# A change to a kernel

A Trainium2 kernel in Tile. Each change is traced through the code before it is run; then its result is given, and at the end why.

## The inputs

From the reference program:

~~~python
D_MODEL = 1024
BATCH = 1
SEQ = 1024
DEPTH = 1
DEC_BATCH = 8
DEC_SEQ = 1
PAST_LEN = 8192
PAGE_SIZE = 128
BRANCH_W = D_MODEL // 2
N_BRANCH = 3
CONV_W = 3
CONV_GROUPS = 8
CHUNK = 128
SGU_HEADS = 8
SGU_HEAD_DIM = BRANCH_W // SGU_HEADS
POOL_WINDOWS = (2, 4, 8, 16)
POOL_GROUPS = len(POOL_WINDOWS)
POOL_GROUP_DIM = BRANCH_W // POOL_GROUPS
POOL_BUF = max(POOL_WINDOWS) - 1
EPS = 1e-6
IN_SIZES = (BRANCH_W, BRANCH_W, BRANCH_W, BRANCH_W,
            BRANCH_W, BRANCH_W, BRANCH_W,
            BRANCH_W, BRANCH_W,
            D_MODEL, D_MODEL, D_MODEL)
IN_COLS = sum(IN_SIZES)
IN_SPLITS = [int(s) for s in np.cumsum(IN_SIZES)[:-1]]
kernel_name = 'hybrid_conv_sgu_pool_decoder_step'
_first_inputs = setup_inputs
_narrow_inputs = setup_inputs
~~~

The reference program's inputs, by name, type and shape:

~~~text
x_prompt: float32 [1, 1024, 1024]
x_sample: float32 [8, 1, 1024]
c_prompt: float32 [1, 1024]
c_sample: float32 [8, 1024]
state_conv: float32 [1, 8, 2, 512]
state_pool: float32 [1, 8, 15, 512]
w_ada: float32 [1, 1024, 3072]
b_ada: float32 [1, 3072]
norm_g: float32 [1, 1024]
w_in: float32 [1, 1024, 7680]
conv_w: float32 [1, 3, 512]
conv_b: float32 [1, 512]
lnv_g: float32 [1, 512]
lnv_b: float32 [1, 512]
sgu_w: float32 [1, 8, 128, 128]
sgu_b: float32 [1, 8, 128]
pool_w: float32 [1, 4, 128, 128]
pool_b: float32 [1, 512]
pool_scale: float32 [1, 512]
w_branch: float32 [1, 3, 512, 1024]
w_out: float32 [1, 1024, 1024]
final_g: float32 [1024]
~~~

## The kernel

This version passes the check below.

~~~python
from contextlib import ExitStack
import numpy as np
import concourse.bass as bass
import concourse.tile as tile
from concourse import mybir
from concourse._compat import with_exitstack
from concourse.masks import make_identity
F32 = mybir.dt.float32
F32R = mybir.dt.float32r
AF = mybir.ActivationFunctionType
ALU = mybir.AluOpType
AX = mybir.AxisListType
P = 128
D = 1024
W = 512
SEQ = 1024
NS = 8
T = SEQ + NS
CN = 344
NC = T // CN
KD = D // P
KW = W // P
NH = 8
EPS = 1e-6
SLOT = 1040
NSLOT = 47
NG1 = 6
EARLY = 2
HP, HS = SEQ // 2, NS // 2
H = HP + HS
HC = H // 2
GC = ((0, HP, 4), (HP, HP, 4), (SEQ, NS, 1))
NB = 6
BS = H // NB
ORDER = (0, 4, 1, 5, 2, 6, 3, 7)
OUTER = (4, 5, 6, 7, 2, 3)
REST = (0, 1)
OC = ((128, 388, 4), (644, 388, 4), (0, 256, 2))
OE = 128
WIN = (2, 4, 8, 16)
def f32(ap):
    return ap.bitcast(F32)
@with_exitstack
def hybrid_step_kernel(ctx: ExitStack, tc: tile.TileContext, ins, outs):
    nc = tc.nc
    ctx.enter_context(tc.manual_schedule())
    cp = ctx.enter_context(tc.tile_pool(name="const", bufs=1))
    sp = ctx.enter_context(tc.tile_pool(name="slots", bufs=NSLOT))
    sm = ctx.enter_context(tc.tile_pool(name="small", bufs=2))
    pp = ctx.enter_context(tc.tile_pool(name="psum", bufs=8, space=bass.MemoryType.PSUM))
    dp = ctx.enter_context(tc.tile_pool(name="spill", bufs=1, space=bass.MemoryType.DRAM))
    def S(name, cols=SLOT, dt=F32, rows=P):
        return sp.tile([rows, cols], dt, tag="T", name=name)
    def S3(name, a, b, dt=F32):
        return sp.tile([P, a, b], dt, tag="T", name=name)
    def DR(name):
        return dp.tile([P, T], F32, tag=name, name=name)
    def halves(ap):
        return ap.rearrange("p (h t) -> p h t", h=2)
    def samples(ap):
        return halves(ap)[:, :, HP:H]
    def by_half(ap):
        return ap.rearrange("p (h t) -> p h t", h=2)
    def PS(name):
        return pp.tile([P, 512], F32, tag="ps", name=name)
    V, A_, G_, PE, Q = nc.vector, nc.scalar, nc.gpsimd, nc.tensor, nc.sync
    def split(src, hi, lo):
        A_.activation(hi, src, AF.Copy)
        V.tensor_tensor(lo, src, f32(hi), ALU.subtract)
    def newton(r, v, q):
        V.tensor_tensor(q, r, r, ALU.mult)
        V.scalar_tensor_tensor(q, q, -0.5, v, ALU.mult, ALU.mult)
        V.scalar_tensor_tensor(r, q, 1.5, r, ALU.add, ALU.mult)
    def chunk(c):
        return slice(c * CN, (c + 1) * CN)
    pk = cp.tile([P, 8 * 9 + 24 + 16], F32, name="pk")
    Q.dma_start(pk, ins["pk"])
    cT = pk[:, 0:72].rearrange("p (k j) -> p k j", k=KD)
    b_ada = pk[:, 72:96]
    norm_g = pk[:, 96:104]
    final_g = pk[:, 104:112]
    ones = cp.tile([P, P], F32, name="ones")
    V.memset(ones, 1.0)
    eps = cp.tile([P, 1], F32, name="eps")
    G_.memset(eps, EPS)
    ident = cp.tile([P, P], F32, name="ident")
    make_identity(nc, ident)
    sel = cp.tile([P, NS], F32, name="sel")
    V.tensor_reduce(sel, ident.rearrange("p (g j) -> p j g", g=4)[:, 0:NS, :], axis=AX.X, op=ALU.add)
    invc = cp.tile([P, 16], F32, name="invc")
    for t in range(16):
        G_.memset(invc[:, t : t + 1], 1.0 / (t + 1))
    sc = cp.tile([P, KD, 32], F32, name="sc")
    V.memset(sc, 0.0)
    warm = cp.tile([P, 1], F32, name="warm")
    A_.activation(warm, ones[:, 0:1], AF.Silu)
    A_.activation(sc[:, :, 0:9], cT, AF.Silu)
    A_.activation(warm, ones[:, 0:1], AF.Sqrt)
    b1 = cp.tile([P, KD], F32, name="b1")
    V.tensor_scalar_add(b1, b_ada[:, 8:16], 1.0)
    Ac = cp.tile([P, KD, 9], F32, name="Ac")
    Sc = cp.tile([P, KD, 9], F32, name="Sc")
    gt = cp.tile([P, KD, 9], F32, name="gt")
    hs = cp.tile([P, KD, 32], F32, name="hs")
    G_.memset(hs, 0.0)
    hhi = [S(f"hhi{k}", T, F32R) for k in range(KD)]
    hlo = [S(f"hlo{k}", T, F32R) for k in range(KD)]
    xh = {}
    xsm = cp.tile([P, KD, NS], F32, name="xsm")
    def cols_of(hf):
        return slice(H * hf, H * hf + H)
    def load_x(k):
        xh[k] = S(f"x{k}", T)
        for hf in range(2):
            Q.dma_start(xh[k][:, H * hf : H * hf + HP], ins[f"xT{hf}"][:, k, :])
        G_.tensor_copy(samples(xh[k]), xsm[:, k, :].rearrange("p (h t) -> p h t", h=2))
    def load_ada(k):
        t = [S3(f"ada{k}_{h}", 4, 256) for h in range(2)]
        for h in range(2):
            Q.dma_start(t[h], ins["ada"][k, :, 4 * h : 4 * h + 4, :])
        return t
    bv = {}
    NV = SEQ // P
    def load_wbv(i):
        k = ORDER[i]
        if i % 2 == 0:
            bv["pair"] = S3(f"bvr{i}", 2, W)
        bv["raw", k] = bv["pair"][:, i % 2, :]
        Q.dma_start(bv["raw", k], ins["wbv"][:, k, :])
    def split_wbv(i):
        k = ORDER[i]
        w = bv["w", k] = S3(f"bvw{k}", 2, W, F32R)
        A_.activation(w[:, 0, :], bv["raw", k], AF.Copy)
        return lambda: V.tensor_tensor(w[:, 1, :], bv["raw", k], f32(w[:, 0, :]), ALU.subtract)
    def row_sums(ps, sq, n, nb, start, stop):
        bs = n // nb
        for b in range(nb):
            PE.matmul(ps[:bs, b : b + 1], lhsT=sq[:, b * bs : (b + 1) * bs], rhs=ones[:, 0:1], start=start and b == 0,
                      stop=stop, skip_group_check=True)
    def sum_squares():
        ps = [PS(f"ss{hf}") for hf in range(2)]
        sq = {}
        for i, k in enumerate(ORDER):
            sq[i] = S(f"sq{k}", T)
            if i < KD - 1:
                A_.activation(sq[i], xh[k], AF.Square)
                if 0 < i < KD - 2:
                    V.tensor_tensor(sq[i], sq[i], sq.pop(i - 1), ALU.add)
                warm_up(6)
        for hf in (1, 0):
            A_.activation(sq[i][:, cols_of(hf)], xh[k][:, cols_of(hf)], AF.Square)
        for hf in (1, 0):
            c = cols_of(hf)
            V.tensor_tensor(sq[i - 1][:, c], sq[i - 1][:, c], sq[i - 2][:, c], ALU.add)
            V.tensor_tensor(sq[i][:, c], sq[i][:, c], sq[i - 1][:, c], ALU.add)
            row_sums(ps[hf], sq[i][:, c], H, NB, True, True)
        return ps
    def rsqrt_mean(name, ps, n, nb):
        bs = n // nb
        v, r, q = (sm.tile([P, 8], F32, tag=f"rm{i}", name=f"rm{i}{name}")[:bs, :nb] for i in range(3))
        V.tensor_scalar(v, ps[:bs, :nb], 1.0 / D, EPS, ALU.mult, ALU.add)
        A_.activation(r, ps[:bs, :nb], AF.Sqrt, scale=1.0 / D, bias=eps[:bs])
        V.reciprocal(r, r)
        newton(r, v, q)
        dg = S(f"dg{name}", n)
        V.tensor_tensor(dg[:bs].rearrange("p (b t) -> p b t", b=nb),
                        ident[:bs, :bs].rearrange("p (o t) -> p o t", o=1).to_broadcast([bs, nb, bs]),
                        r.rearrange("p (b o) -> p b o", o=1).to_broadcast([bs, nb, bs]), ALU.mult)
        return dg
    def spread(name, dg, n, nb):
        bs = n // nb
        ps = PS(f"sp{name}")
        PE.matmul(ps[:, :n], lhsT=ones[:bs, :], rhs=dg[:bs, :n], start=True, stop=True)
        return ps[:, :n]
    rs_ = {"B": S("rB", T)}
    def rstd_all(hf, dg):
        return [spread(f"x{hf}{s}", dg[:, s * HC : (s + 1) * HC], HC, NB // 2) for s in range(2)]
    def rstd_keep(hf, ps):
        for s in range(2):
            A_.activation(rs_["B"][:, H * hf + HC * s : H * hf + HC * s + HC], ps[s], AF.Copy)
    def h_norm_first(k, hf, ps):
        for s in range(2):
            c = slice(H * hf + HC * s, H * hf + HC * s + HC)
            V.tensor_tensor(xh[k][:, c], xh[k][:, c], ps[s], ALU.mult)
    def h_norm(k, c):
        V.tensor_tensor(xh[k][:, c], xh[k][:, c], rs_["B"][:, c], ALU.mult)
    def h_mod(k, h0, h1):
        x = halves(xh[k])[:, h0:h1, :]
        a, b, s = x[:, :, 0:HP], x[:, :, HP:H], slice(1 + HS * h0, 1 + HS * h1)
        sam = lambda t: t.rearrange("p (h t) -> p h t", t=HS)
        A_.activation(a, a, AF.Identity, scale=Ac[:, k, 0:1], bias=Sc[:, k, 0:1])
        G_.tensor_tensor(b, b, sam(Ac[:, k, s]), ALU.mult)
        G_.tensor_tensor(b, b, sam(Sc[:, k, s]), ALU.add)
        G_.tensor_copy(sam(hs[:, k, HS * h0 : HS * h1]), b)
        A_.activation(halves(hhi[k])[:, h0:h1, :], x, AF.Copy)
    def h_lo(k, h0, h1):
        c = slice(H * h0, H * h1)
        V.tensor_tensor(hlo[k][:, c], xh[k][:, c], f32(hhi[k][:, c]), ALU.subtract)
    def ada_mm(k, t):
        ps = PS(f"pada{k}")
        for r in range(2):
            for g in range(4):
                kk = 4 * r + g
                PE.matmul(ps[32 * g : 32 * g + 32, :256], lhsT=sc[:, kk, :], rhs=t[r][:, g, :],
                          start=r == 0, stop=r == 1)
        sb = sm.tile([P, 256], F32, tag="adap", name=f"adap{k}")
        A_.activation(sb, ps[:, :256], AF.Copy)
        return sb, ps[:, 256:512]
    def ada_tr(k, sb, ps):
        for h in range(2):
            PE.transpose(ps[:, h * P : (h + 1) * P], sb[:, h * P : (h + 1) * P], ident)
        s = sm.tile([P, 2, 9], F32, tag="adas", name=f"adas{k}")
        V.tensor_reduce(s, ps.rearrange("p (h g j) -> p h j g", h=2, g=4)[:, :, 0:9, :],
                        axis=AX.X, op=ALU.add)
        V.tensor_scalar(Sc[:, k, :], s[:, 0, :], b_ada[:, k : k + 1], None, ALU.add)
        V.tensor_scalar(Ac[:, k, :], s[:, 1, :], b1[:, k : k + 1], norm_g[:, k : k + 1], ALU.add, ALU.mult)
    def warm_up(n):
        ps = PS("warm") if n else None
        for i in range(n):
            PE.matmul(ps[:, :P], lhsT=ones, rhs=ones, start=True, stop=True)
    tt = {}
    def t_steps(k):
        a, b = xh[k], xh[k + 4]
        def first():
            if k % 2 == 0:
                tt["f", k // 2] = S3(f"t1f{k}", 2, H)
            G_.tensor_tensor(tt["f", k // 2][:, k % 2, :], a[:, H:], a[:, :H], ALU.subtract)
            G_.tensor_tensor(b[:, H:], b[:, H:], a[:, H:], ALU.subtract)
        def hi(n, t):
            tt[n, k] = S3(f"t{n}_{k}", 2, H, F32R)
            A_.activation(tt[n, k][:, 0, :], t, AF.Copy)
        def lo(n, t):
            V.tensor_tensor(tt[n, k][:, 1, :], t, f32(tt[n, k][:, 0, :]), ALU.subtract)
        t3, t2, t4 = b[:, H:], a[:, :H], b[:, :H]
        def second():
            V.tensor_tensor(t2, t3, a[:, :H], ALU.add)
            hi(3, t3)
            hi(2, t2)
        def third():
            V.tensor_tensor(t4, t4, t2, ALU.subtract)
            hi(4, t4)
        def fourth():
            lo(4, t4)
            del xh[k], xh[k + 4]
        return [first, second, lambda: lo(3, t3), third, lambda: lo(2, t2), fourth]
    def t1_split():
        for k in range(KW):
            split(tt["f", k // 2][:, k % 2, :], hhi[k][:, H:], hlo[k][:, H:])
        del tt["f", 0], tt["f", 1]
    vacc = {}
    def v_mm(i, k, start, stop):
        c0 = i * P + HS * (i >= NV // 2)
        w, lh, ll = bv["w", k], hhi[k][:, c0 : c0 + P], hlo[k][:, c0 : c0 + P]
        PE.matmul(vacc[i], lhsT=lh, rhs=w[:, 0, :], start=start, stop=False)
        PE.matmul(vacc[i], lhsT=lh, rhs=w[:, 1, :], start=False, stop=False)
        PE.matmul(vacc[i], lhsT=ll, rhs=w[:, 0, :], start=False, stop=stop)
    warm_up(13)
    Q.dma_start(xsm, ins["xT2"])
    for k in ORDER:
        load_x(k)
    ada = {}
    for i in range(3):
        load_wbv(i)
        ada[i] = load_ada(ORDER[i])
    every = slice(0, T)
    ss = sum_squares()
    dg = {1: rsqrt_mean("x1", ss[1], H, NB)}
    w_lo = {0: split_wbv(0)}
    dg[0] = rsqrt_mean("x0", ss[0], H, NB)
    sb = {0: ada_mm(ORDER[0], ada.pop(0))}
    w_lo.pop(0)()
    sp_ = {1: rstd_all(1, dg[1])}
    h_norm_first(ORDER[0], 1, sp_[1])
    ada_tr(ORDER[0], *sb.pop(0))
    sp_[0] = rstd_all(0, dg[0])
    h_mod(ORDER[0], 1, 2)
    h_norm_first(ORDER[0], 0, sp_[0])
    rstd_keep(1, sp_.pop(1))
    h_mod(ORDER[0], 0, 1)
    rstd_keep(0, sp_.pop(0))
    h_lo(ORDER[0], 1, 2)
    h_lo(ORDER[0], 0, 1)
    h_norm(ORDER[1], every)
    sb[1] = ada_mm(ORDER[1], ada.pop(1))
    w_lo[1] = split_wbv(1)
    for i in OUTER:
        vacc[i] = PS(f"v{i}")
    t_todo = []
    def t_next(n):
        for f in t_todo[:n]:
            f()
        del t_todo[:n]
    for i in range(KD):
        k = ORDER[i]
        if i + 2 < KD:
            ada[i + 2] = load_ada(ORDER[i + 2])
            load_wbv(i + 2)
        if i % 2:
            t_todo += t_steps(ORDER[i - 1])
        if i == 0:
            for j in OUTER[:3]:
                v_mm(j, k, True, False)
        if i + 1 < KD:
            n = ORDER[i + 1]
            ada_tr(n, *sb.pop(i + 1))
            h_mod(n, 0, 2)
            w_lo.pop(i + 1)()
        if i:
            for j in OUTER[:3]:
                v_mm(j, k, False, i == KD - 1)
        if i + 2 < KD:
            sb[i + 2] = ada_mm(ORDER[i + 2], ada.pop(i + 2))
            w_lo[i + 2] = split_wbv(i + 2)
            h_norm(ORDER[i + 2], every)
        t_next(1 if i + 2 < KD else 2)
        if i + 1 < KD:
            h_lo(n, 0, 2)
        for j in OUTER[3:]:
            v_mm(j, k, i == 0, i == KD - 1)
        t_next(1)
    del rs_["B"], bv["pair"]
    dg = ss = None
    t_next(2)
    jobs = []
    behind = []
    class Job:
        def __init__(self, dma=None, split=None, mm=None, post=None, dur=0.0, ahead=(34.0, 23.0)):
            self.dma, self.split, self.mm, self.post = dma, split, mm, post
            self.dur, self.ahead = dur, ahead
            jobs.append(self)
    def later(cost, f):
        behind.append((cost, f))
    def do_behind(room=None):
        while behind and (room is None or room > 0):
            cost, f = behind.pop(0)
            f()
            if room is not None:
                room -= cost
    def wjob(name, src, parts, kk, rhs, post, share=None, idx=0, ahead=(34.0, 23.0)):
        st = share if share is not None else {}
        def dma():
            if "raw" in st:
                return
            st["raw"] = S(f"{name}r", parts * kk * P)
            Q.dma_start(st["raw"], src)
        def spl():
            if "hi" in st:
                return
            st["hi"] = S(f"{name}h", parts * kk * P, F32R)
            st["lo"] = S(f"{name}l", parts * kk * P, F32R)
            split(st["raw"], st["hi"], st["lo"])
        def mm():
            rhi, rlo = rhs()
            ps = [PS(f"{name}{idx}p{c}") for c in range(NC)]
            for k in range(kk):
                f = slice((idx * kk + k) * P, (idx * kk + k + 1) * P)
                for c in range(NC):
                    PE.matmul(ps[c][:, :CN], lhsT=st["hi"][:, f], rhs=rhi[k][:, chunk(c)], start=k == 0, stop=False)
                for c in range(NC):
                    PE.matmul(ps[c][:, :CN], lhsT=st["hi"][:, f], rhs=rlo[k][:, chunk(c)], start=False, stop=False)
                for c in range(NC):
                    PE.matmul(ps[c][:, :CN], lhsT=st["lo"][:, f], rhs=rhi[k][:, chunk(c)], start=False,
                              stop=k == kk - 1)
            st["ps", idx] = [p[:, :CN] for p in ps]
        Job(dma, spl, mm, lambda: post(st["ps", idx]), dur=kk * NC * 3 * 0.157, ahead=ahead)
    y_d = {(br, j): DR(f"yd{br}_{j}") for br in range(3) for j in range(KW)}
    sig_d = {(br, m): DR(f"sd{br}_{m}") for br in range(3) for m in range(KD)}
    def finish_y(y, br, j):
        Q.dma_start(y_d[br, j], y)
    def b_block(n, k, cols):
        if n in ("B11", "T1"):
            c = slice(cols.start + H * (n == "T1"), cols.stop + H * (n == "T1"))
            return hhi[k][:, c], hlo[k][:, c]
        if n in ("B21", "B22"):
            c = slice(cols.start + H * (n == "B22"), cols.stop + H * (n == "B22"))
            return hhi[k + KW][:, c], hlo[k + KW][:, c]
        return tt[n, k][:, 0, cols], tt[n, k][:, 1, cols]
    def pair_jobs(name, n1, n2, post, o1=None, after=None, early_b21=False):
        st = {}
        cs = [slice(i * HC, (i + 1) * HC) for i in range(2)]
        def dma():
            for x, n in (("a", n1), ("b", n2)):
                st[x] = S(f"{name}{x}", KD * P)
                if n >= 0:
                    Q.dma_start(st[x], ins["win"][n])
                else:
                    Q.dma_start(st[x].rearrange("p (k f) -> p k f", k=KD),
                                ins["w1"][:, :, (-n - 1) * P : -n * P].rearrange("k p f -> p k f"))
        def spl(blk, src):
            def f():
                a, b = st["a"], st["b"]
                if blk == "T1":
                    s = st["s"] = S3(f"{name}s", 2, W)
                    V.tensor_tensor(s[:, 0, :], b[:, :W], b[:, W:], ALU.add)
                    V.tensor_tensor(s[:, 1, :], s[:, 0, :], a[:, :W], ALU.subtract)
                if blk == 3:
                    V.tensor_tensor(b[:, :W], a[:, :W], b[:, :W], ALU.subtract)
                if blk == "B22":
                    V.tensor_tensor(a[:, W:], a[:, W:], st["s"][:, 1, :], ALU.subtract)
                w = st["w", blk] = S3(f"{name}w{blk}", 2, W, F32R)
                split(src(), w[:, 0, :], w[:, 1, :])
            return f
        def mm(bank, blk, start, stop):
            def f():
                w = st["w", blk]
                for s in range(2):
                    if start:
                        st[bank, s] = PS(f"{name}{bank}{s}")
                    o = st[bank, s][:, :HC]
                    for k in range(KW):
                        bh, bl = b_block(blk, k, cs[s])
                        f_ = slice(k * P, (k + 1) * P)
                        PE.matmul(o, lhsT=w[:, 0, f_], rhs=bh, start=start and k == 0, stop=False,
                                  skip_group_check=True)
                        PE.matmul(o, lhsT=w[:, 0, f_], rhs=bl, start=False, stop=False, skip_group_check=True)
                        PE.matmul(o, lhsT=w[:, 1, f_], rhs=bh, start=False, stop=stop and k == KW - 1,
                                  skip_group_check=True)
                del st["w", blk]
            return f
        def snap(bank, to):
            def f():
                st[to] = S(f"{name}{to}", H)
                for s in range(2):
                    A_.activation(st[to][:, cs[s]], st[bank, s][:, :HC], AF.Copy)
            return f
        def first(half, bank, other):
            def f():
                if "O1" not in st and o1 is None:
                    st["O1"] = S(f"{name}o1", T)
                for s in range(2):
                    ps, x = st[bank, s][:, :HC], st[other][:, cs[s]]
                    if o1 is None:
                        V.tensor_tensor(st["O1"][:, half * H + s * HC : half * H + (s + 1) * HC], ps, x, ALU.add)
                    else:
                        o1(half, s, ps, x)
                    del st[bank, s]
                del st[other]
            return f
        def second():
            st["O2"] = S(f"{name}o2", T)
            for s in range(2):
                V.tensor_tensor(st["O2"][:, H + s * HC : H + (s + 1) * HC], st["B1", s][:, :HC], st["p5"][:, cs[s]],
                                ALU.add)
            del st["p5"]
        def last():
            post(st.pop("O1", None), st.pop("O2"), [st.pop(("B1", s))[:, :HC] for s in range(2)])
            st.clear()
        a = lambda h: (lambda: st["a"][:, h * W : (h + 1) * W])
        b = lambda h: (lambda: st["b"][:, h * W : (h + 1) * W])
        sm_ = lambda h: (lambda: st["s"][:, h, :])
        steps = [
            (a(0), "B1", "B11", True, False, snap("B1", "p1")),
            (sm_(0), "B5", "T1", True, False, snap("B5", "p5")),
            (sm_(1), "B1", 2, False, False, snap("B1", "u2")),
            (a(1), "B2", "B21", True, True, first(0, "B2", "p1")),
            (b(0), "B1", 3, False, False, second),
            (a(1), "B5", "B22", False, True, first(1, "B5", "u2")),
            (b(1), "B1", 4, False, True, last),
        ]
        if early_b21:
            steps.insert(1, steps.pop(3))
        for i, (src, bank, blk, start, stop, do) in enumerate(steps):
            Job(dma if i == 0 else None, spl(blk, src), mm(bank, blk, start, stop), do, dur=2.85,
                ahead=(24.0, 12.0 if early_b21 and i == 0 else 6.0))
            if after and i in after:
                after[i]()
    vstat = cp.tile([P, NV + 1, 2], F32, name="vstat")
    def bv_dma2():
        bv["g"] = S3("lnv", 2, W)
        Q.dma_start(bv["g"][:, 0, :], ins["lnv_g"].partition_broadcast(P))
        Q.dma_start(bv["g"][:, 1, :], ins["lnv_b"].partition_broadcast(P))
        bv["ws"] = S3("ws", NH, P)
        Q.dma_start(bv["ws"], ins["wsT"])
        G_.affine_select(out=bv["ws"], in_=bv["ws"], pattern=[[0, NH], [1, P]], compare_op=ALU.is_ge,
                         fill=0.0, base=0, channel_multiplier=-1)
        bv["bias2"] = S3("sgub", 8, P)
        bv["bias"] = bv["bias2"][:, 0:4, :]
        bv["col"] = cp.tile([P, 2, KW], F32, name="lnvc")
        for i, x in enumerate(("lnv_g", "lnv_b")):
            Q.dma_start(bv["col"][:, i, :], ins[x].rearrange("(g p) -> p g", p=P))
        bv["w00"] = cp.tile([P, 4], F32, name="w00")
        for e in range(2):
            rows = slice(64 * e, 64 * e + 64)
            Q.dma_start(bv["bias"][rows], ins["sgu_b"].rearrange("(g e) t -> e g t", e=2)[e].partition_broadcast(64))
            Q.dma_start(bv["w00"][rows], ins["w00"][e].partition_broadcast(64))
    stat = []
    def v_keep(i):
        if ("v", i // 2) not in bv:
            bv["v", i // 2] = S3(f"v{i // 2}", 2, W)
        A_.activation(bv["v", i // 2][:, i % 2, :], vacc.pop(i), AF.Gelu_apprx_tanh)
        if i in REST:
            for j in range(NV):
                if ("v", j // 2) in bv and j not in stat:
                    stat.append(j)
                    later(1.3, lambda j=j: v_stat(j, bv["v", j // 2][:, j % 2, :], P))
    def rest_job():
        def mm():
            for i in REST:
                vacc[i] = PS(f"v{i}")
            for k in ORDER:
                for i in REST:
                    v_mm(i, k, k == ORDER[0], k == ORDER[-1])
                del bv["w", k]
        def post():
            for i in REST:
                v_keep(i)
            later(0.6, v_scale)
            for j in range(NV):
                later(1.3, lambda j=j: v_norm_t(j))
        Job(small_dma, None, mm, post, dur=11.2)
    def v_scale():
        rs = bv["rs"] = v_rsqrt(0, NV, P)
        nm = bv["nm"] = sm.tile([P, NV], F32, tag="nm", name="nm")
        V.scalar_tensor_tensor(nm, vstat[:, 0:NV, 0], -1.0, rs, ALU.mult, ALU.mult)
    def after_h():
        for i in OUTER:
            v_keep(i)
        t_next(len(t_todo))
        t1_split()
        bvs_mm()
    def v_stat(i, v, n):
        b6 = sm.tile([P, 6], F32, tag="bn", name=f"bn{i}")
        V.bn_stats(b6[:n], v)
        V.bn_aggr(vstat[:n, i, :], b6[:n])
    def v_rsqrt(i0, m, n):
        va, rs, q = (sm.tile([P, NV], F32, tag=f"vn{j}", name=f"vn{j}_{i0}")[:n, :m] for j in range(3))
        V.tensor_scalar(va, vstat[:n, i0 : i0 + m, 1], EPS, None, ALU.add)
        A_.activation(rs, va, AF.Sqrt)
        V.reciprocal(rs, rs)
        newton(rs, va, q)
        return rs
    def v_norm(i, v, rs, n):
        V.tensor_scalar(v, v, vstat[:n, i, 0:1], rs, ALU.subtract, ALU.mult)
        V.tensor_tensor(v, v, bv["g"][:n, 0, :], ALU.mult)
        V.tensor_tensor(v, v, bv["g"][:n, 1, :], ALU.add)
    def v_norm_t(i):
        v, j = bv["v", i // 2][:, i % 2, :], slice(i, i + 1)
        A_.activation(v, v, AF.Identity, scale=bv["rs"][:, j], bias=bv["nm"][:, j])
        if i == NV - 1:
            vp = S("v_p", W)
            later(0.7, lambda: V.tensor_tensor(vp, v, bv["g"][:, 0, :], ALU.mult))
            def keep():
                V.tensor_tensor(vp, vp, bv["g"][:, 1, :], ALU.add)
                Q.dma_start(outs["v_p"], vp)
            later(0.7, keep)
    def mix_bias():
        ps = PS("rows")
        for g in range(KW):
            for e in range(2):
                PE.matmul(ps[64 * e : 64 * e + 64, g * P : (g + 1) * P], lhsT=ones[:, 0:64], rhs=bv["ws"][:, 2 * g + e, :],
                          start=True, stop=True)
        b = bv["mb"] = bv["bias2"][:, 4:8, :]
        for g in range(KW):
            V.scalar_tensor_tensor(b[:, g, :], ps[:, g * P : (g + 1) * P], bv["col"][:, 1, g : g + 1], bv["bias"][:, g, :],
                                   ALU.mult, ALU.add)
    def bvs_mm():
        ps = PS("bvs")
        for r in range(2):
            for g in range(4):
                kk = 4 * r + g
                PE.matmul(ps[32 * g : 32 * g + 32, :], lhsT=hs[:, kk, :], rhs=bv["raw", kk],
                          start=r == 0, stop=r == 1)
        bv["vv"] = S3("vsamples", 2, W)
        A_.activation(bv["vv"][:, 0, :], ps, AF.Copy)
        for k in range(KD):
            del bv["raw", k]
    def bvs_sum():
        bv["ps"] = PS("bvs2")
        PE.matmul(bv["ps"][:NS], lhsT=sel, rhs=bv["vv"][:, 0, :], start=True, stop=True)
    def bvs_post():
        bv["vs"] = bv["vv"][:NS, 1, :]
        A_.activation(bv["vs"], bv["ps"][:NS], AF.Gelu_apprx_tanh)
        v_stat(NV, bv["vs"], NS)
        v_norm(NV, bv["vs"], v_rsqrt(NV, 1, NS), NS)
        Q.dma_start(outs["v_s"], bv["vs"])
    mix, done = {}, {}
    def sgu_job(g):
        st = {}
        def mm():
            for hf in range(2):
                ps = st[hf] = PS(f"mix{g}_{hf}")
                for c in range(4):
                    ch = 4 * hf + c
                    for e in range(2):
                        v = bv["v", ch // 2][:, ch % 2, g * P + 64 * e : g * P + 64 * e + 64]
                        PE.matmul(ps[64 * e : 64 * e + 64, c * P : (c + 1) * P], lhsT=v,
                                  rhs=bv["ws"][:, 2 * g + e, :], start=True, stop=True)
            st["s"] = PS(f"vsT{g}")
            PE.transpose(st["s"][:, :NS], bv["vs"][:, g * P : (g + 1) * P], ident[:NS, :NS])
        def post():
            m = mix[g] = S(f"mix{g}", T)
            for hf in range(2):
                V.scalar_tensor_tensor(m[:, H * hf : H * hf + HP].rearrange("p (c t) -> p c t", c=4),
                                       st[hf].rearrange("p (c t) -> p c t", c=4), bv["col"][:, 0, g : g + 1],
                                       bv["mb"][:, g : g + 1, :].to_broadcast([P, 4, P]), ALU.mult, ALU.add)
            V.tensor_scalar(samples(m), by_half(st["s"][:, :NS]), bv["w00"][:, g : g + 1], bv["bias"][:, g, 0:1],
                            ALU.mult, ALU.add)
            if g == KW - 1:
                later(0.5, small_copy)
                for x in [x for x in bv if x not in ("col", "w00")]:
                    del bv[x]
        Job(None, None, mm, post, dur=1.9)
    def b_pair(name, n, i, func):
        def post(o0, o1, ps):
            for c in range(2):
                A_.activation(o1[:, c * HC : (c + 1) * HC], ps[c], func)
            A_.activation(o1[:, H:], o1[:, H:], func)
            A_.activation(o0, o0, func)
            for j, o in enumerate((o0, o1)):
                later(1.3, lambda o=o, g=2 * i + j: y_b(g, o))
        return f"{name}{i}", n[0], n[1], post
    def y_b(g, o):
        V.tensor_tensor(mix[g], mix[g], o, ALU.mult)
        done[g] = done.get(g, 0) + 1
        if done[g] == 2:
            finish_y(mix.pop(g), 1, g)
    pk2 = cp.tile([P, 24], F32, name="pk2")
    stc = cp.tile([P, 4, NS, 2], F32, name="stc")
    stp = cp.tile([P, 4, NS, 15], F32, name="stp")
    cnew_p = cp.tile([P, 4, 2], F32, name="cnew_p")
    cnew_s = cp.tile([P, 4, NS, 2], F32, name="cnew_s")
    pnew_p = cp.tile([P, 4, 15], F32, name="pnew_p")
    pnew_s = cp.tile([P, 4, NS, 15], F32, name="pnew_s")
    conv_w = lambda j, t: pk2[:, 3 * j + t : 3 * j + t + 1]
    conv_b = pk2[:, 12:16]
    pool_b = pk2[:, 16:20]
    pool_s = pk2[:, 20:24]
    def small_dma():
        Q.dma_start(pk2, ins["pk2"])
        Q.dma_start(stc, ins["stc"])
        Q.dma_start(stp, ins["stp"])
    def small_copy():
        V.tensor_copy(cnew_s[:, :, :, 0], stc[:, :, :, 1])
        V.tensor_copy(pnew_s[:, :, :, 0:14], stp[:, :, :, 1:15])
    def a_pairs(j, n):
        st = {}
        def conv(z):
            def keep():
                V.tensor_copy(cnew_p[:, j, :], z[:, H + HP - 2 : H + HP])
                V.tensor_copy(cnew_s[:, j, :, 1].rearrange("p (h t) -> p h t", h=2), samples(z))
                st["cv"] = S(f"cv{j}", T)
                V.tensor_scalar(st["cv"], z, conv_w(j, 2), conv_b[:, j : j + 1], ALU.mult, ALU.add)
            def tap(t, s):
                cv = st["cv"]
                zh, ch = halves(z), halves(cv)
                V.scalar_tensor_tensor(ch[:, :, s:HP], zh[:, :, 0 : HP - s], conv_w(j, t), ch[:, :, s:HP], ALU.mult,
                                       ALU.add)
                V.scalar_tensor_tensor(cv[:, H : H + s], z[:, HP - s : HP], conv_w(j, t), cv[:, H : H + s], ALU.mult,
                                       ALU.add)
                V.scalar_tensor_tensor(samples(cv), by_half(stc[:, j, :, t]), conv_w(j, t), samples(cv), ALU.mult,
                                       ALU.add)
            later(1.1, keep)
            later(1.5, lambda: tap(1, 1))
            later(1.5, lambda: tap(0, 2))
        def post_z(ac, ah, ps):
            z = ac
            for i in range(2):
                c = slice(i * HC, (i + 1) * HC)
                V.tensor_tensor(z[:, c], ps[i], ac[:, c], ALU.mult)
            later(0.7, lambda: V.tensor_tensor(z[:, H:], ah[:, H:], z[:, H:], ALU.mult))
            conv(z)
        def post_g(ab, ag, ps):
            for i in range(2):
                A_.activation(ag[:, i * HC : (i + 1) * HC], ps[i], AF.Silu)
            A_.activation(ag[:, H:], ag[:, H:], AF.Silu)
            def gate():
                V.tensor_tensor(ab, ab, st.pop("cv"), ALU.mult)
            def keep():
                V.tensor_tensor(ab, ab, ag, ALU.mult)
                finish_y(ab, 0, j)
                if j == KW - 1:
                    Q.dma_start(outs["conv_p"], cnew_p)
                    Q.dma_start(outs["conv_s"], cnew_s)
            later(1.3, gate)
            later(1.3, keep)
        return (f"az{j}", n, n + 1, post_z), (f"ag{j}", n + 2, n + 3, post_g)
    def c_pair(g, n):
        st = {}
        w = WIN[g]
        def o1(half, s, ps, x):
            if "xc" not in st:
                st["xc"] = S(f"xc{g}")
                G_.memset(st["xc"][:, 0:16], 0.0)
                st["xs"] = sm.tile([P, NS], F32, tag="xs", name=f"xs{g}")
            m = HC - HS * s
            c0 = 16 + HP * half + HC * s
            V.tensor_tensor(st["xc"][:, c0 : c0 + m], ps[:, :m], x[:, :m], ALU.add)
            if s:
                V.tensor_tensor(st["xs"][:, HS * half : HS * half + HS], ps[:, m:], x[:, m:], ALU.add)
        def post(_, cg, ps):
            for i in range(2):
                A_.activation(cg[:, i * HC : (i + 1) * HC], ps[i], AF.Silu)
            A_.activation(cg[:, H:], cg[:, H:], AF.Silu)
            st["sg"] = cg
            xc, xs_ = st["xc"], st["xs"]
            box = {"s": xc, "sh": 1}
            def keep():
                V.tensor_copy(pnew_p[:, g, :], xc[:, 16 + SEQ - 15 : 16 + SEQ])
                V.tensor_copy(pnew_s[:, g, :, 14], xs_)
            def double():
                s, sh = box["s"], box["sh"]
                n = S(f"s{g}_{sh}")
                lo = 2 * sh - 1
                V.tensor_tensor(n[:, lo:SLOT], s[:, lo:SLOT], s[:, lo - sh : SLOT - sh], ALU.add)
                box["s"], box["sh"] = n, 2 * sh
            def mean():
                s = box.pop("s")
                pm = st["pm"] = S(f"pm{g}", T)
                V.scalar_tensor_tensor(halves(pm)[:, :, 0:HP], by_half(s[:, 16:SLOT]), 1.0 / w, by_half(xc[:, 16:SLOT]),
                                       ALU.mult, ALU.subtract)
                V.tensor_tensor(pm[:, 0 : w - 1], s[:, 16 : 15 + w], invc[:, 0 : w - 1], ALU.mult)
                V.tensor_tensor(pm[:, 0 : w - 1], pm[:, 0 : w - 1], xc[:, 16 : 15 + w], ALU.subtract)
            def mean_s():
                rd = sm.tile([P, NS], F32, tag="rd", name=f"rd{g}")
                V.tensor_reduce(rd, stp[:, g, :, 16 - w : 15], axis=AX.X, op=ALU.add)
                V.tensor_tensor(rd, rd, xs_, ALU.add)
                V.scalar_tensor_tensor(samples(st["pm"]), by_half(rd), 1.0 / w, by_half(xs_), ALU.mult, ALU.subtract)
                st.pop("xc")
            def split_pm():
                st["hi"] = S(f"pmh{g}", T, F32R)
                st["lo"] = S(f"pml{g}", T, F32R)
                split(st.pop("pm"), st["hi"], st["lo"])
            later(0.3, keep)
            for _ in range(g + 1):
                later(1.3, double)
            later(1.5, mean)
            later(0.5, mean_s)
            later(1.3, split_pm)
        def post_p(ps):
            y = S(f"yc{g}", T)
            for c in range(NC):
                V.tensor_scalar(y[:, chunk(c)], ps[c], pool_b[:, g : g + 1], pool_s[:, g : g + 1], ALU.add, ALU.mult)
            def keep():
                V.tensor_tensor(y, y, st.pop("sg"), ALU.mult)
                finish_y(y, 2, g)
                if g == KW - 1:
                    Q.dma_start(outs["pool_p"], pnew_p)
                    Q.dma_start(outs["pool_s"], pnew_s)
            later(1.3, keep)
        def rhs():
            while "hi" not in st:
                behind.pop(0)[1]()
            return [st["hi"]], [st["lo"]]
        return (f"cx{g}", n, n + 1, post, o1), post_p, rhs
    acc = {}
    mhi, mlo = {}, {}
    def split_merged(m):
        mhi[m] = S(f"mh{m}", T, F32R)
        mlo[m] = S(f"ml{m}", T, F32R)
        split(acc.pop(m), mhi[m], mlo[m])
    def gate_pair(br, i, n):
        def post(g0, g1, ps):
            for c in range(2):
                A_.activation(g1[:, c * HC : (c + 1) * HC], ps[c], AF.Sigmoid)
            A_.activation(g1[:, H:], g1[:, H:], AF.Sigmoid)
            A_.activation(g0, g0, AF.Sigmoid)
            Q.dma_start(sig_d[br, 2 * i], g0)
            Q.dma_start(sig_d[br, 2 * i + 1], g1)
        return f"g{br}_{i}", n, n + 1, post
    yhi, ylo = {}, {}
    def merge_jobs(n, br):
        share = {}
        ys = {}
        def y_dma():
            do_behind()
            for j in range(KW):
                ys[j] = S(f"yr{br}_{j}", T)
                Q.dma_start(ys[j], y_d[br, j])
        def y_split():
            for j in range(KW):
                yhi[br, j] = S(f"yh{br}_{j}", T, F32R)
                ylo[br, j] = S(f"yl{br}_{j}", T, F32R)
                split(ys.pop(j), yhi[br, j], ylo[br, j])
        Job(y_dma, y_split, ahead=(20.0, 8.0) if n == 0 else (40.0, 18.0))
        for m in range(KD):
            st = {}
            def s_dma(st=st, m=m):
                st["s"] = S(f"sig{br}_{m}", T)
                Q.dma_start(st["s"], sig_d[br, m])
            def post_p(ps, st=st, m=m):
                s = st.pop("s")
                if n == 0:
                    a = acc[m] = S(f"acc{m}", T)
                    for c in range(NC):
                        V.tensor_tensor(a[:, chunk(c)], ps[c], s[:, chunk(c)], ALU.mult)
                else:
                    for c in range(NC):
                        V.tensor_tensor(s[:, chunk(c)], ps[c], s[:, chunk(c)], ALU.mult)
                    V.tensor_tensor(acc[m], acc[m], s, ALU.add)
                if n == 2 and m < EARLY:
                    split_merged(m)
            if m % 2 == 0:
                share = {}
            Job(s_dma, ahead=(17.0, 0.0))
            wjob(f"p{br}_{m // 2}", ins["wbr"][br, m // 2], 2, KW,
                 lambda: ([yhi[br, j] for j in range(KW)], [ylo[br, j] for j in range(KW)]),
                 post_p, share, m % 2, ahead=(18.0, 12.0))
    def gate_job(b):
        st = {}
        def dma():
            st["raw"] = [S3(f"gr{b}_{i}", 2, 512) for i in range(4)]
            for i in range(4):
                Q.dma_start(st["raw"][i], ins["ada_g"][:, 2 * i : 2 * i + 2, 512 * b : 512 * b + 512])
        def mm():
            ps = PS(f"pg{b}")
            for r in range(2):
                for g in range(4):
                    kk = 4 * r + g
                    PE.matmul(ps[32 * g : 32 * g + 32, :], lhsT=sc[:, kk, :], rhs=st["raw"][kk // 2][:, kk % 2, :],
                              start=r == 0, stop=r == 1)
            st["p"] = S(f"gp{b}", 512)
            A_.activation(st["p"], ps, AF.Copy)
            st["raw"] = None
        def mm2():
            ps = PS(f"pgt{b}")
            for i in range(4):
                PE.transpose(ps[:, i * P : (i + 1) * P], st["p"][:, i * P : (i + 1) * P], ident)
            s = sm.tile([P, 4, 9], F32, tag="gs", name=f"gs{b}")
            V.tensor_reduce(s, ps.rearrange("p (f g j) -> p f j g", f=4, g=4)[:, :, 0:9, :], axis=AX.X, op=ALU.add)
            bg = b_ada[:, 16 + 4 * b : 20 + 4 * b].rearrange("p (f o) -> p f o", o=1)
            V.tensor_tensor(gt[:, 4 * b : 4 * b + 4, :], s, bg.to_broadcast([P, 4, 9]), ALU.add)
        Job(dma=dma, mm=mm, dur=2.0, ahead=(12.0, 0.0))
        return lambda: Job(mm=mm2, dur=0.5)
    after_h()
    rest_job()
    jobs[0].post = lambda p=jobs[0].post: (bv_dma2(), p())
    cj = [c_pair(g, 34 + 2 * g) for g in range(KW)]
    gates = [gate_pair(1, i, 18 + 2 * i) for i in range(KW)] + [gate_pair(0, i, 26 + 2 * i) for i in range(KW)]
    gates += [gate_pair(2, i, 42 + 2 * i) for i in range(KW)]
    pw = {}
    mixing = {i + 2: lambda i=i: sgu_job(i) for i in range(KW)}
    mixing[0] = lambda: Job(mm=lambda: (bvs_sum(), mix_bias()), post=bvs_post, dur=1.5)
    pairs = [(gates.pop(0), None), (gates.pop(0), None)]
    pairs += [(b_pair("u", (-1 - 2 * i, -2 - 2 * i), i, AF.Gelu_apprx_tanh), (mixing, None)[i]) for i in range(2)]
    pairs += [(b_pair("bg", ((-5, -6), (0, 1))[i], i, AF.Silu), None) for i in range(2)]
    for j in range(KW):
        pairs += [(x, None) for x in a_pairs(j, 2 + 4 * j)]
    for g in range(KW):
        pairs.append((cj[g][0], None))
        def pw_job(g=g):
            wjob("pw", ins["pw"], 4, 1, cj[g][2], cj[g][1], pw, g, ahead=(14.0, 6.0))
        pairs.append((gates.pop(0), None))
        pairs.append((gates.pop(0), {0: pw_job}))
    pairs += [(x, None) for x in gates]
    for i, (args, after) in enumerate(pairs):
        pair_jobs(*args, after=after, early_b21=i == 0)
    merge_jobs(0, 1)
    g2 = [gate_job(0)]
    g2.append(gate_job(1))
    merge_jobs(1, 0)
    for f in g2:
        f()
    merge_jobs(2, 2)
    wo_h, wo_l, xr, oacc = {}, {}, {}, {}
    def split_part(m, cols):
        split(acc[m][:, cols], mhi[m][:, cols], mlo[m][:, cols])
    def split_first(m):
        if m >= EARLY:
            mhi[m] = S(f"mh{m}", T, F32R)
            mlo[m] = S(f"ml{m}", T, F32R)
            split_part(m, slice(0, H))
    def split_rest(m):
        if m >= EARLY:
            split_part(m, slice(H, T))
            del acc[m]
    def o_mm3(o, f, k, cols, start, stop):
        w = slice(f * P, (f + 1) * P)
        PE.matmul(o, lhsT=wo_h[k][:, w], rhs=cols(mhi[k]), start=start, stop=False)
        PE.matmul(o, lhsT=wo_h[k][:, w], rhs=cols(mlo[k]), start=False, stop=False)
        PE.matmul(o, lhsT=wo_l[k][:, w], rhs=cols(mhi[k]), start=False, stop=stop)
    def o_cols(c, ap):
        if c < len(OC) - 1:
            return ap[:, OC[c][0] : OC[c][0] + OC[c][1]]
        return halves(ap)[:, :, 0:OE]
    def o_like(c, ap):
        return ap if c < len(OC) - 1 else by_half(ap)
    def o_job(k):
        st = {}
        def dma():
            st["raw"] = S(f"wor{k}", D)
            Q.dma_start(st["raw"], ins["wo"][k])
        def spl():
            wo_h[k] = S(f"woh{k}", D, F32R)
            wo_l[k] = S(f"wol{k}", D, F32R)
            split(st.pop("raw"), wo_h[k], wo_l[k])
            if k == 1:
                split_first(EARLY)
        def mm():
            if k + EARLY + 1 < KD:
                split_first(k + EARLY + 1)
            for f in range(KD):
                if k == 0:
                    oacc[f] = PS(f"o0_{f}")
                o_mm3(oacc[f][:, : OC[0][1]], f, k, lambda x: o_cols(0, x), k == 0, k == KD - 1)
        def post():
            for f in (2 * k - 4, 2 * k - 3):
                if 0 <= f < KD:
                    xr[f] = S(f"xr{f}", T)
                    Q.dma_start(halves(xr[f])[:, :, 0:HP], by_half(ins["xf"][f, :, 0:SEQ]))
                    Q.dma_start(samples(xr[f]), by_half(ins["xf"][f, :, SEQ:T]))
            split_rest(k)
        Job(dma, spl, mm, post, dur=4.3, ahead=(16.0, 9.5))
    for k in range(KD):
        o_job(k)
    begins = [0.0]
    for j in jobs:
        begins.append(begins[-1] + j.dur)
    ahead = {"dma": 0, "split": 0}
    def run_ahead(i, what, n, upto=None):
        while ahead[what] < len(jobs):
            j = ahead[what]
            f = getattr(jobs[j], what)
            if upto is not None:
                if j > upto:
                    return
            elif f and j > i and begins[j] - begins[i] > jobs[j].ahead[n]:
                return
            ahead[what] += 1
            if f:
                if what == "split":
                    run_ahead(i, "dma", 0, j)
                f()
    for i, job in enumerate(jobs):
        run_ahead(i, "dma", 0)
        run_ahead(i, "split", 1)
        if job.mm:
            job.mm()
        do_behind(0.45 * job.dur)
        if job.post:
            job.post()
    ssq, yz = {}, {}
    def o_post(c, f, ps):
        n = OC[c][1]
        x = o_cols(c, xr[f])
        ps = o_like(c, ps)
        if c < len(OC) - 1:
            m = n - HS
            V.scalar_tensor_tensor(x[:, :m], ps[:, :m], gt[:, f, 0:1], x[:, :m], ALU.mult, ALU.add)
            t = sm.tile([P, HS], F32, tag="gx", name=f"gx{f}")
            V.tensor_tensor(t, ps[:, m:n], gt[:, f, 1 + HS * c : 1 + HS * c + HS], ALU.mult)
            V.tensor_tensor(x[:, m:], x[:, m:], t, ALU.add)
        else:
            V.scalar_tensor_tensor(x, ps, gt[:, f, 0:1], x, ALU.mult, ALU.add)
        if c == len(OC) - 1 and f in (4, 5):
            yz[f] = S(f"yz{f}", n)
            G_.tensor_scalar(o_like(c, yz[f]), x, final_g[:, f : f + 1], None, ALU.mult)
        if f == 0:
            ssq[c] = S(f"ssq{c}", n)
            A_.activation(o_like(c, ssq[c]), x, AF.Square)
        else:
            sq = sm.tile([P, 512], F32, tag="sq", name=f"osq{c}_{f}")[:, :n]
            A_.activation(o_like(c, sq), x, AF.Square)
            if f < KD - 1:
                V.tensor_tensor(ssq[c], ssq[c], sq, ALU.add)
            else:
                ssq[c] = ssq[c], sq
    def o_norm(c):
        c0, n, nb = OC[c]
        ps = PS(f"ss_o{c}")
        row_sums(ps, ssq[c][0], n, nb, True, False)
        row_sums(ps, ssq[c][1], n, nb, False, True)
        ssq[c] = rsqrt_mean(f"o{c}", ps, n, nb)
    def o_out(c):
        c0, n, nb = OC[c]
        r = spread(f"o{c}", ssq.pop(c), n, nb)
        if c < len(OC) - 1:
            t0 = c0 - HS * c
            for f in range(KD):
                x = o_cols(c, xr[f])
                V.scalar_tensor_tensor(x, x, final_g[:, f : f + 1], r, ALU.mult, ALU.mult)
                Q.dma_start(outs["y"][f, :, t0 : t0 + n - HS], x[:, : n - HS])
                Q.dma_start(outs["y"][f, :, SEQ + HS * c : SEQ + HS * c + HS], x[:, n - HS :])
            return
        rc = S("rc", n)
        A_.activation(rc, r, AF.Copy)
        for f0 in (0, 2, 4, 6):
            yo = S3(f"yo{f0}", 2, n)
            for f in range(f0, f0 + 2):
                y = yo[:, f - f0, :]
                if f in yz:
                    G_.tensor_tensor(y, yz[f], rc, ALU.mult)
                else:
                    V.scalar_tensor_tensor(by_half(y), o_cols(c, xr[f]), final_g[:, f : f + 1], by_half(rc), ALU.mult,
                                           ALU.mult)
            for h in range(2):
                Q.dma_start(outs["y"][f0 : f0 + 2, :, HP * h : HP * h + OE].rearrange("f p t -> p f t"),
                            yo[:, :, OE * h : OE * h + OE])
    for f in range(KD):
        o_post(0, f, oacc.pop(f))
    for c in range(1, len(OC)):
        n = OC[c][1]
        for f in range(KD):
            ps = PS(f"o{c}_{f}")[:, :n]
            for k in range(KD):
                o_mm3(o_like(c, ps), f, k, lambda x, c=c: o_cols(c, x), k == 0, k == KD - 1)
            o_post(c, f, ps)
            if f == 2:
                o_norm(c - 1)
            if f == 3:
                o_out(c - 1)
    o_norm(len(OC) - 1)
    o_out(len(OC) - 1)
def kernel(x_prompt, x_sample, c_prompt, c_sample, state_conv, state_pool, w_ada, b_ada, norm_g, w_in, conv_w,
           conv_b, lnv_g, lnv_b, sgu_w, sgu_b, pool_w, pool_b, pool_scale, w_branch, w_out, final_g):
    import concourse.bacc as _bacc
    from concourse.bass_utils import run_bass_kernel_spmd as _run
    asc = np.ascontiguousarray
    x_prompt, x_sample, c_prompt, c_sample = (np.asarray(a) for a in (x_prompt, x_sample, c_prompt, c_sample))
    state_conv, state_pool, w_ada, b_ada, norm_g, w_in, conv_w, conv_b, lnv_g, lnv_b = (
        np.asarray(a)[0] for a in (state_conv, state_pool, w_ada, b_ada, norm_g, w_in, conv_w, conv_b, lnv_g, lnv_b))
    sgu_w, sgu_b, pool_w, pool_b, pool_scale, w_branch, w_out = (
        np.asarray(a)[0] for a in (sgu_w, sgu_b, pool_w, pool_b, pool_scale, w_branch, w_out))
    final_g = np.asarray(final_g)
    xp, xs = x_prompt[0], x_sample[:, 0]
    def cols(v):
        return v.reshape(-1, P).T
    x_all = np.concatenate([xp, xs], 0)
    c_all = np.concatenate([c_prompt, c_sample], 0)
    wk = w_in.reshape(KD, P, -1)
    def tiles(c0, n):
        return wk[:, :, c0 : c0 + n * P].reshape(KD, P, n, P).transpose(2, 1, 0, 3)
    off = {n: 512 * i for i, n in enumerate(("ab", "ac", "ah", "ag", "bu", "bv", "bg", "cx", "cg"))}
    off |= {"ma": 4608, "mb": 5632, "mc": 6656}
    t = {n: tiles(off[n], 4) for n in ("ab", "ac", "ah", "ag", "bg", "cx", "cg")}
    t |= {n: tiles(off[n], 8) for n in ("ma", "mb", "mc")}
    order = [t["bg"][j] for j in range(NG1 - KW, KW)]
    for j in range(KW):
        order += [t["ac"][j], t["ah"][j], t["ab"][j], t["ag"][j]]
    order += list(t["mb"]) + list(t["ma"])
    for g in range(4):
        order += [t["cx"][g], t["cg"][g]]
    order += list(t["mc"])
    adak = w_ada.reshape(KD, P, 3, KD, P)
    xk = x_all.reshape(T, KD, P)
    arrays = {
        "pk": np.concatenate([c_all.reshape(9, KD, P).transpose(2, 1, 0).reshape(P, 72), cols(b_ada), cols(norm_g),
                              cols(final_g)], 1),
        "pk2": np.concatenate([conv_w.reshape(3, KW, P).transpose(2, 1, 0).reshape(P, 12), cols(conv_b),
                               cols(pool_b), cols(pool_scale)], 1),
        "xf": xk.transpose(1, 2, 0),
        "ada": adak[:, :, 0:2].transpose(3, 1, 0, 2, 4).reshape(KD, P, KD, 2 * P),
        "ada_g": w_ada[:, 2 * D :].reshape(KD, P, D).transpose(1, 0, 2),
        "w1": np.concatenate([wk[:, :, off["bu"] : off["bu"] + W],
                              wk[:, :, off["bg"] : off["bg"] + NG1 * P - W]], 2),
        "win": np.stack(order).reshape(len(order), P, KD * P),
        "wbv": wk[:, :, off["bv"] : off["bv"] + W].transpose(1, 0, 2),
        "wbr": w_branch.reshape(3, KW, P, 4, 2, P).transpose(0, 3, 2, 4, 1, 5).reshape(3, 4, P, 2 * KW * P),
        "wo": w_out.reshape(KD, P, D),
        "pw": pool_w.transpose(1, 0, 2).reshape(P, 4 * P),
        "wsT": sgu_w.transpose(2, 0, 1),
        "w00": sgu_w[:, 0, 0].reshape(4, 2).T,
        "sgu_b": sgu_b,
        "stc": state_conv.reshape(NS, 2, KW, P).transpose(3, 2, 0, 1),
        "stp": state_pool.reshape(NS, 15, KW, P).transpose(3, 2, 0, 1),
        "lnv_g": lnv_g, "lnv_b": lnv_b,
    }
    arrays |= {f"xT{i}": xk[c0 : c0 + n].transpose(2, 1, 0) for i, (c0, n, _) in enumerate(GC)}
    arrays = {f"in_{n}": asc(a) for n, a in arrays.items()}
    shapes = {"y": (KD, P, T), "conv_p": (P, 4, 2), "conv_s": (P, 4, NS, 2), "pool_p": (P, 4, 15),
              "pool_s": (P, 4, NS, 15), "v_p": (P, W), "v_s": (NS, W)}
    nc = _bacc.Bacc("TRN2", target_bir_lowering=False, num_devices=1)
    ins = {n[3:]: nc.dram_tensor(n, a.shape, mybir.dt.from_np(a.dtype), kind="ExternalInput").ap()
           for n, a in arrays.items()}
    outs = {n: nc.dram_tensor(f"out_{n}", s, F32, kind="ExternalOutput").ap() for n, s in shapes.items()}
    with tile.TileContext(nc) as tc:
        hybrid_step_kernel(tc, ins, outs)
    r = _run(nc, [arrays], core_ids=[0]).results[0]
    r = {n: r[f"out_{n}"] for n in shapes}
    y = r["y"].transpose(2, 0, 1).reshape(T, D)
    return (
        y[:SEQ].reshape(1, SEQ, D),
        y[SEQ:].reshape(NS, 1, D),
        r["conv_p"].transpose(2, 1, 0).reshape(1, 1, 2, W),
        r["conv_s"].transpose(2, 3, 1, 0).reshape(1, NS, 2, W),
        r["pool_p"].transpose(2, 1, 0).reshape(1, 1, 15, W),
        r["pool_s"].transpose(2, 3, 1, 0).reshape(1, NS, 15, W),
        r["v_p"].reshape(1, 1, P, W),
        r["v_s"].reshape(1, NS, 1, W),
    )
~~~

## The check

Each version is built for the chip and then run in the instruction-level simulator with its race detector on. The run must end, and the outputs must be finite and agree with the reference within bounds. A version can fail by a data race, a semaphore race, a deadlock, NaN or inf, wrong values, a read of memory that it has not written, or a refusal by the build. The simulator fills memory that was never written with NaN and refuses most reads of bytes that still belong to an earlier tile. Tile gives a tile its slot at its first write; tiles of one tag take their slots in the order in which the code first writes them, while other ready work may be reordered; a deadlock over slots is found when the kernel is built.

## Change 1, to the kernel above

~~~diff
--- before.py
+++ after.py
@@ -23,7 +23,7 @@
 NH = 8
 EPS = 1e-6
 SLOT = 1040
-NSLOT = 47
+NSLOT = 44
 NG1 = 6
 EARLY = 2
 HP, HS = SEQ // 2, NS // 2
~~~

### Trace

1. The diff has one hunk: `NSLOT = 47` becomes `NSLOT = 44`. It sets `bufs` of the pool `slots`, whose only tag is `"T"`, used by every `S(...)` and `S3(...)` tile. PSUM tags, shapes, indices, the `small` and `const` pools and all operands are unaltered. SBUF use falls by three slots of 1040*4 = 4160 B, so space is not at issue.

2. Question: how many "T" tiles are live at once in code order, counting from first write to last access? The early part comes first. Eight `x` tiles, two wbv pairs and three ada loads of two tiles make 16, and the squares in `sum_squares` add at most eight, giving 24. That is below 44, so this part closes.

3. Main loop. In `load_wbv` a new pair is made when `i % 2 == 0`, leaving 4 raw tiles in use after the loop. They stay needed because `bvs_mm` reads `rhs=bv["raw", kk]` after the loop. `split_wbv` makes 8 `bvw` tiles, and `rest_job` reads all of them later through `v_mm`. `hhi` and `hlo` reach 16, read by `v_mm` and `b_block`.

4. The `t_todo` count is run by hand. Six steps are added at i = 1, 3, 5 and 7 (k = 0, 1, 2, 3). Trip 0 runs none; trips 1 to 5 run two each, so 10; trips 6 and 7 run 2+1 each, so 6. That is 16 of 24. `t_next(2)` after the loop makes 18. Exactly the six steps of k = 3 remain; all steps for k = 0, 1, 2 are done.

5. Live tiles when `after_h()` begins: raw 4; bvw 8; hhi and hlo 16; `t1f0` and `t1f2` 2; `t3`, `t2`, `t4` for k = 0, 1, 2 make 9; `x3` and `x7` 2. The sum is 41. The last reads of `rB`, of the ada tiles and of the diagonals all lie before this point.

6. `for i in OUTER: v_keep(i)` runs next. Indices 4,5 make v2, indices 6,7 make v3 and indices 2,3 make v1: three tiles read later by the `v_stat` and `sgu_job` code. Live is 44, so the new pool is exactly full.

7. `t_next(len(t_todo))` follows. `first()` for k = 3 reuses `tt["f", 1]`, since a new one is made only for even k. `second()` calls `hi(3, t3)`, whose `A_.activation(tt[n, k][:, 0, :], t, AF.Copy)` is the first write of tile 45. `hi(2, t2)` gives 46 and `hi(4, t4)` gives 47. Only after `third()` do the last reads of `xh[k]` and `xh[k + 4]` come, in `lo(2, t2)` and `lo(4, t4)`, and release two. The peak of 47 equals the old constant, which supports the count.

8. Question: does anything end its life before tile 45 is written? `x3` and `x7` are read by `lo(3, t3)`, by `third` and by `lo(2, t2)`, all behind that activation. The `t1f` pair is read in `t1_split`, after `t_next`. The bvw and v tiles are read in later jobs. The t3/t2/t4 tiles of k = 0..2 are read in `pair_jobs`. None is free.

9. Question: could reordering save it? The `bvs_mm` matmuls on PE read raw tiles and need only `hs` and a PSUM tile, so they do not depend on tile 45 by data. Running them early would free four slots. However, they stand later in the code, and their result goes to `vsamples`, another "T" tile behind tile 45. The kernel enters `tc.manual_schedule()`, which points to written order. How that mode treats a blocked slot is the remaining doubt. The `t1_split` copies cannot help: their ACT copies stand behind the blocked copy in the written order of ACT, which `tc.manual_schedule()` keeps.

10. Remaining places: slot indices are not used in address arithmetic, so a smaller pool cannot by itself cause out-of-range access, NaN or a wrong value. Later phases need not be counted once `after_h` exceeds 44.

11. Weighing: the 45th live tile waits for a release that code order places behind its own first write. The shortage is three slots in that code order. The forecast is a slot deadlock found by the build at the `t3_3` copy. One escape is that PE runs the `bvs_mm` matmuls while ACT waits.

Verdict before the run: it deadlocks (chance of passing: 8 in 100).

### Result

The version deadlocked.

~~~text
DeadlockException: Deadlock detected!
Tile mix0_1585 (needed by I-1586, InstTensorScalarPtr from kernel.py::593) is waiting for a slot of tag 'T' of pool 'slots' (bufs=44); all of that tag's slots are held by hhi0_114, hhi1_115, hhi2_116, hhi3_117, hhi4_118, hhi5_119, hhi6_120, hhi7_121, hlo0_122, hlo1_123, hlo2_124, hlo3_125, hlo4_126, hlo5_127, hlo6_128, hlo7_129, sgub_919, t2_0_482, t2_1_647, t2_2_751, t2_3_826, t3_0_480, t3_1_645, t3_2_749, t3_3_824, t4_0_537, t4_1_701, t4_2_764, t4_3_830, u0a_1146, u0b_1148, u0p1_1459, u0p5_1528, u0s_1426, u0u2_1562, u0wB21_1535, u1a_1531, u1b_1533, v0_928, v1_818, v2_812, v3_815, vsamples_85 [cut]
Tile u0B21_1606 (needed by I-1607, InstMatmult from kernel.py::413) is waiting for a slot of tag 'ps' of pool 'psum' (bufs=8); all of that tag's slots are held by mix0_0_1565, mix0_1_1574, u0B10_1432, u0B11_1445, u0B20_1593, u0B50_1499, u0B51_1512, vsT0_1583.
If the tiles on a line above must be live at the same time, raise bufs= for their tag or give some of them another tag.
  line 1065, in kernel: with tile.TileContext(nc) as tc:
~~~

## Why change 1 failed

Another version passed the same check. Against the failing version:

~~~diff
--- before.py
+++ after.py
@@ -23,7 +23,7 @@
 NH = 8
 EPS = 1e-6
 SLOT = 1040
-NSLOT = 44
+NSLOT = 47
 NG1 = 6
 EARLY = 2
 HP, HS = SEQ // 2, NS // 2
@@ -38,6 +38,7 @@
 OC = ((128, 388, 4), (644, 388, 4), (0, 256, 2))
 OE = 128
 WIN = (2, 4, 8, 16)
+XQ = 6
 def f32(ap):
     return ap.bitcast(F32)
 @with_exitstack
@@ -112,7 +113,8 @@
     def load_x(k):
         xh[k] = S(f"x{k}", T)
         for hf in range(2):
-            Q.dma_start(xh[k][:, H * hf : H * hf + HP], ins[f"xT{hf}"][:, k, :])
+            q = A_ if hf and k in ORDER[:XQ] else Q
+            q.dma_start(xh[k][:, H * hf : H * hf + HP], ins[f"xT{hf}"][:, k, :])
         G_.tensor_copy(samples(xh[k]), xsm[:, k, :].rearrange("p (h t) -> p h t", h=2))
     def load_ada(k):
         t = [S3(f"ada{k}_{h}", 4, 256) for h in range(2)]
~~~

The message reports a circular wait over slots. In `sgu_job(0)`'s `post`, the `V.scalar_tensor_tensor` that first writes `mix0` needs a "T" slot, and all 44 are held. The printed list names 43 holders and is cut; the last is likely `ws`.

The holders are:
- 16 `hhi`/`hlo`, 12 `t2`/`t3`/`t4` and four `v` tiles
- seven u0 tiles: `u0a`, `u0b`, `u0p1`, `u0p5`, `u0s`, `u0u2`, `u0wB21`
- the prefetched `u1a` and `u1b`
- `sgub` and `vsamples`

On the PSUM side, the matmul for `u0B21` needs a bank. All eight are held: `mix0_0`, `mix0_1`, `vsT0`, `u0B10`, `u0B11`, `u0B20`, `u0B50`, `u0B51`. The mix banks and `vsT0` are released only after `post` writes `mix0`. `u0wB21` and `u0p1` are released only after the B2 matmuls that need the bank. The `v` tiles and `ws` wait for the later `sgu_job` calls, queued behind.

`NSLOT = 47` gives the three slots back and removes the shortage, a cure. The rule, that a tile holds its slot until its last accessor has run, comes from the message and Tile's slot allocation.

On a chip. The build stops while the instructions are being ordered, so no program exists and nothing reaches a chip.

The trace in hindsight. The forecast was right, and the shortage from `NSLOT` is the cause, but the predicted place was wrong. Steps 5 to 7 decided it; their code-order recount of 41, 44 and 47 stands.

Step 8, "None is free", is false: `t3_3`, `t2_3` and `t4_3` all appear among the holders, so slots did come free. Step 10, "Later phases need not be counted", is false: the stop is in the later `mix0` phase. Step 11, "slot deadlock found by the build at the `t3_3` copy", is false: it is at `mix0`.

Step 9 left reordering open as a guess. The result settles that slots came free, likely because the PE ran the `bvs_mm` and `rest_job` matmuls, ending the raw and `bvw` tiles; no message shows that order.

To carry over. When `bufs` of a shared tag is cut, count the live tiles in every phase, prefetched ones included, and treat a code-order count as a bound that other engines' progress can relax. Follow PSUM banks together with the slots, since a full pool and full banks can close one cycle.
